# A change to a kernel

A Trainium2 kernel in Tile for eight cores. Each change is traced through the code before it is run; then its result is given, and at the end why.

## The inputs

From the reference program:

~~~python
D_MODEL = 2048
BATCH = 1
SEQ = 256
DEPTH = 1
HEAD_DIM = 128
N_HEADS = D_MODEL // HEAD_DIM
N_HEADS_FOX = N_HEADS // 2
N_HEADS_DIL = N_HEADS - N_HEADS_FOX
D_FOX = N_HEADS_FOX * HEAD_DIM
D_DIL = N_HEADS_DIL * HEAD_DIM
D_MIX = D_FOX + D_DIL
SPLIT_SIZES = (D_FOX, D_FOX, D_FOX, N_HEADS_FOX, D_DIL, D_DIL, D_DIL)
SPLIT_POINTS = tuple(int(s) for s in np.cumsum(SPLIT_SIZES)[:-1])
N_IN = int(sum(SPLIT_SIZES))
D_FF = 4 * D_MODEL
Q_BLOCK = 128
DIL_PATTERNS = ((128, 1), (512, 4), (2048, 16))
DIL_BLOCK = 128
REL_BUCKETS = 32
REL_MAX_DISTANCE = 2048
NORM_EPS = 1e-6
NEG_INF = -1e30
kernel_name = "hymba_fox_dilated_hybrid"
_drawn_inputs = setup_float32
def setup_float32(seed: int = 0) -> dict:
    key = jax.random.key(0)
    ks = jax.random.split(key, 12)
    f32 = jnp.float32
    return {
        "x": jax.random.normal(ks[0], (BATCH, SEQ, D_MODEL), f32),
        "norm1_g": 1.0 + 0.02 * jax.random.normal(ks[1], (DEPTH, D_MODEL), f32),
        "w_in": jax.random.normal(ks[2], (DEPTH, D_MODEL, N_IN), f32) * D_MODEL ** -0.5,
        "forget_b": jax.random.uniform(ks[3], (DEPTH, N_HEADS_FOX), f32, 1.0, 4.0),
        "rel_bias": 0.5 * jax.random.normal(ks[4], (REL_BUCKETS, N_HEADS_DIL), f32),
        "outnorm_a_g": 1.0 + 0.02 * jax.random.normal(ks[5], (DEPTH, D_FOX), f32),
        "outnorm_b_g": 1.0 + 0.02 * jax.random.normal(ks[6], (DEPTH, D_DIL), f32),
        "w_out": jax.random.normal(ks[7], (DEPTH, D_MIX, D_MODEL), f32) * D_MIX ** -0.5,
        "norm2_g": 1.0 + 0.02 * jax.random.normal(ks[8], (DEPTH, D_MODEL), f32),
        "w_mlp_in": jax.random.normal(ks[9], (DEPTH, D_MODEL, D_FF), f32) * D_MODEL ** -0.5,
        "w_mlp_out": jax.random.normal(ks[10], (DEPTH, D_FF, D_MODEL), f32) * D_FF ** -0.5,
        "final_norm_g": 1.0 + 0.02 * jax.random.normal(ks[11], (D_MODEL,), f32),
    }
def setup_float32(seed=0):
    import zlib
    import numpy as np
    out = dict(_drawn_inputs(seed))
    spreads = {}
    factors = {'outnorm_a_g': 5.104, 'outnorm_b_g': 5.101, 'norm2_g': 3.784, 'final_norm_g': 2.908}
    for name, (base, spread) in spreads.items():
        noise = np.random.default_rng([zlib.crc32(name.encode()), seed]).standard_normal(out[name].shape)
        drawn = base * np.exp(spread * noise) if base else spread * noise
        out[name] = __import__('jax').numpy.asarray(drawn.astype(out[name].dtype))
    for name, factor in factors.items():
        out[name] = (out[name] * factor).astype(out[name].dtype)
    return out
def setup_inputs():
    return {k: jnp.asarray(v).astype(jnp.bfloat16) for k, v in setup_float32(0).items()}
~~~

## The kernel

This version passes the check below.

~~~python
import math
import numpy as np
from concourse import mybir
import concourse.bass as bass
BF = mybir.dt.bfloat16
F32 = mybir.dt.float32
AF = mybir.ActivationFunctionType
ALU = mybir.AluOpType
AX = mybir.AxisListType
NEG = -1e30
EPS = 1e-6
NTOEP = 383
def input_shard_spec():
    c = ("core_a", "core_b", "hbm")
    return {
        "w_out": (None, None, c),
        "w_mlp_in": (None, None, c),
        "w_mlp_out": (None, c, None),
        "norm2_g": (None, c),
    }
def _tables():
    dist = 255 - np.arange(NTOEP)
    d = np.maximum(dist.astype(np.float32), np.float32(1.0))
    large = 16 + (np.log(d / np.float32(16)) / np.float32(math.log(2048 / 16)) * np.float32(16)).astype(np.int32)
    bucket = np.where(dist < 16, dist, np.minimum(large, 31))
    n = np.zeros(NTOEP, np.int64)
    for dil in (1, 4, 16):
        n += (dist >= 0) & (dist % dil == 0) & (dist <= 128 * dil)
    bf = mybir.dt.np(BF)
    onehot = np.zeros((35, NTOEP), np.float32)
    for m in range(NTOEP):
        if n[m] > 0:
            onehot[bucket[m], m] = 1.0
            hi = np.float32(np.float32(math.log(n[m])).astype(bf))
            onehot[32, m] = hi
            onehot[33, m] = math.log(n[m]) - hi
        else:
            onehot[32, m] = NEG
        onehot[34, m] = 0.0 if dist[m] >= 0 else NEG
    flags = np.zeros((128, 8, 4), np.float32)
    for r in range(8):
        fox = 1.0 if r < 4 else 0.0
        flags[:32, r, 0] = 1.0 - fox
        flags[32:34, r, 1] = 1.0 - fox
        flags[34, r, 1] = fox
        flags[:, r, 2] = fox
        flags[:, r, 3] = 1.0 - fox
    return onehot.astype(bf), flags
def kernel(tc, ins, outs):
    nc = tc.nc
    ds = bass.ds
    V, S, G, T_, Y = nc.vector, nc.scalar, nc.gpsimd, nc.tensor, nc.sync
    onehot_np, flags_np = _tables()
    onehot_d = nc.inline_tensor(onehot_np, name="onehot_tab")
    flags_d = nc.inline_tensor(flags_np, name="flags_tab")
    out = outs[0][0]
    sync_dep = mybir.DependencyInfo(mybir.DependencyClass.Sync, mybir.DependencyReason.DATA)
    def after(load, ins_):
        tc.add_manual_dep(load.ins, ins_.ins.name, sync_dep, reason="pace the weight stream")
    with (
        tc.sbuf_pool(name="sb", bufs=1) as sb,
        tc.psum_pool(name="ps", bufs=1) as psum,
        tc.manual_schedule(),
    ):
        def bank(tag, shape, dt=F32):
            return psum.tile(shape, dt, name=f"ps{tag}", tag=tag)
        Yall = [[sb.tile([128, 8, 128], BF, name=f"yall{t}{h}") for h in range(2)] for t in range(2)]
        Hall = [[sb.tile([128, 8, 128], BF, name=f"hall{t}{j}") for j in range(2)] for t in range(2)]
        Sall = [sb.tile([128, 8, 1], F32, name=f"sall{t}") for t in range(2)]
        S2all = [sb.tile([128, 8, 1], F32, name=f"s2all{t}") for t in range(2)]
        slots = [[sb.tile([128, 8, 64], BF, name=f"slots{t}{n}") for n in range(4)] for t in range(2)]
        xres = [sb.tile([128, 256], BF, name=f"xres{t}") for t in range(2)]
        fing = [sb.tile([128, 8, 256], BF, name=f"fing{t}") for t in range(2)]
        wf = sb.tile([128, 8, 16], BF, name="wf")
        shared = [wf[:]] + [a[:] for l in (*Yall, *Hall, Sall, S2all, *slots, xres, fing) for a in l]
        x = sb.tile([128, 2, 2048], BF, name="x")
        xr = ins["x"][0].rearrange("(t p) d -> p t d", p=128)
        rows = sb.tile([16, 128], BF, name="rows")
        rows2 = sb.tile([18, 128], BF, name="rows2")
        oneh = sb.tile([35, NTOEP], BF, name="oneh")
        flags8 = sb.tile([128, 8, 4], F32, name="flags8")
        rb8 = sb.tile([32, 8], BF, name="rb8")
        fb8 = sb.tile([128, 8], BF, name="fb8")
        wz = sb.tile([128, 512], BF, name="wz")
        V.memset(wz[:], 0.0)
        S.dma_start(out=x[:, 0, 0:1024], in_=xr[:, 0, 0:1024])
        Y.dma_start(out=rows[:], in_=ins["norm1_g"][0].rearrange("(c p) -> c p", p=128))
        S.dma_start(out=x[:, 0, 1024:2048], in_=xr[:, 0, 1024:2048])
        S.preload_act_table_set("natural_log_exp_and_others")
        wi = ins["w_in"][0].rearrange("(c p) n -> p c n", p=128)
        pid = Y.partition_id()
        base = pid * 256 + (pid // 4) * 2056
        w = sb.tile([128, 16, 3, 256], BF, name="w")
        def load_w(c0, c1):
            for c in range(c0, c1):
                src_ = wi[:, c, ds(base, 256)]
                row, one = [list(d) for d in src_.ap]
                Y.dma_start(out=w[:, c, :, :], in_=bass.AP(src_.tensor, src_.offset, [row, [1024, 3], one]))
        load_w(0, 2)
        wfm = sb.tile([128, 16], BF, name="wfm")
        Y.dma_start(out=wfm[:].rearrange("p (c h) -> p c h", h=8),
                    in_=ins["w_in"][0][ds(pid * 256, 256), 3072:3080].rearrange("(c p) h -> p c h", p=128))
        Y.dma_start(out=x[:, 1, :], in_=xr[:, 1, :])
        load_w(2, 4)
        load_w(4, 8)
        S.dma_start(out=rows2[0:8, :], in_=ins["outnorm_a_g"][0].rearrange("(c p) -> c p", p=128))
        S.dma_start(out=rows2[8:16, :], in_=ins["outnorm_b_g"][0].rearrange("(c p) -> c p", p=128))
        S.dma_start(out=rows2[16:18, :], in_=ins["norm2_g"][0].rearrange("(c p) -> c p", p=128))
        S.dma_start(out=fb8[:], in_=ins["forget_b"][0:1, :].to_broadcast([128, 8]))
        vid = V.partition_id()
        vquad = (vid % 4) * 2
        w1 = sb.tile([128, 16, 1024], BF, name="w1")
        wo = sb.tile([128, 16, 256], BF, name="wo")
        w2 = sb.tile([128, 8, 2048], BF, name="w2")
        gfin = sb.tile([128, 256], BF, name="gfin")
        wor = ins["w_out"][0].rearrange("(c p) n -> p c n", p=128)
        w1r = ins["w_mlp_in"][0].rearrange("(c p) n -> p c n", p=128)
        w1_order = [c for j in range(2) for c in range(j, 16, 2)]
        w1_next = [0]
        def load_w1(k, gate=None):
            for _ in range(k):
                if w1_next[0] == 16:
                    return
                c = w1_order[w1_next[0]]
                w1_next[0] += 1
                ld = Y.dma_start(out=w1[:, c, :], in_=w1r[:, c, :])
                if gate is not None:
                    after(ld, gate)
                    gate = None
        ident = sb.tile([128, 128], BF, name="ident")
        anti = sb.tile([128, 128], BF, name="anti")
        ntri = sb.tile([128, 256], BF, name="ntri")
        blk = sb.tile([128, 128], F32, name="blk")
        ones = sb.tile([128, 1], BF, name="ones")
        onef = sb.tile([128, 128], F32, name="onef")
        epst = sb.tile([128, 1], F32, name="epst")
        tvw = sb.tile([35, 2], BF, name="tvw")
        flags = sb.tile([128, 4], F32, name="flags")
        V.memset(epst[:], EPS)
        V.memset(ones[:], 1.0)
        V.memset(tvw[:], 0.0)
        G.memset(ident[:], 1.0)
        G.affine_select(out=ident[:], in_=ident[:], pattern=[[1, 128]], compare_op=ALU.is_equal, fill=0.0, base=0, channel_multiplier=-1)
        G.dma_start(out=flags8[:], in_=flags_d[:, :, :])
        G.dma_start(out=rb8[:], in_=ins["rel_bias"][:, :])
        G.dma_start(out=oneh[:], in_=onehot_d[:, :])
        G.memset(anti[:], 1.0)
        G.affine_select(out=anti[:], in_=anti[:], pattern=[[1, 128]], compare_op=ALU.is_equal, fill=0.0, base=-127, channel_multiplier=1)
        G.memset(onef[:], 1.0)
        G.memset(ntri[:], -1.0)
        G.affine_select(out=ntri[:], in_=ntri[:], pattern=[[1, 256]], compare_op=ALU.is_ge, fill=0.0, base=0, channel_multiplier=-1)
        G.memset(blk[:], 1.0)
        blkv = blk[:].rearrange("p (b k) -> p b k", k=8)
        G.affine_select(out=blkv, in_=blkv, pattern=[[-8, 16], [0, 8]], compare_op=ALU.is_ge, fill=0.0, base=0, channel_multiplier=1)
        G.affine_select(out=blkv, in_=blkv, pattern=[[8, 16], [0, 8]], compare_op=ALU.is_ge, fill=0.0, base=7, channel_multiplier=-1)
        def keep_warm(k, tag, n=128):
            warm = bank(tag, [128, 512])
            for _ in range(k):
                T_.matmul(warm[:, 0:n], lhsT=wz[:, 0:128], rhs=wz[:, 0:n], start=True, stop=True)
        with tc.collective(replica_groups=[list(range(8))], shared_outs=shared, sems=25) as cc:
            sems = iter(cc.sems)
            sem = {k: next(sems) for k in
                   ["wf"] + [f"y{t}{h}" for t in range(2) for h in range(2)] + [f"h{t}{j}" for t in range(2) for j in range(2)]
                   + [f"{a}{t}" for a in ("sy", "sx", "xr", "fin") for t in range(2)]
                   + [f"s{t}{n}" for t in range(2) for n in range(4)]}
            def gather(dst, src_, key):
                cc.remote_dma_broadcast_einops(dst, src_, remote_sem=sem[key], repeat="R p f -> S p R f")
            def arrive(dst, key):
                cc.wait_inc(sem[key], 16, acquire=[dst])
            gv = sb.tile([128, 16], F32, name="gv")
            gv2 = sb.tile([128, 18], F32, name="gv2")
            g2 = gv2[:, 16:18]
            go = sb.tile([128, 2], F32, name="go")
            gtmp = sb.tile([128, 2], F32, name="gtmp")
            fb = sb.tile([128, 2], F32, name="fb")
            tv = sb.tile([2, 2, NTOEP], BF, name="tv")
            tb = sb.tile([128, 2, 2, 256], BF, name="tb")
            junk = sb.tile([128, 2048], BF, name="junk")
            junkv = sb.tile([128, 2048], BF, name="junkv")
            hT = [[sb.tile([128, 4, 128], BF, name=f"hT{t}{b}") for b in range(4)] for t in range(2)]
            r1 = [sb.tile([128, 1], F32, name=f"r1{t}") for t in range(2)]
            rs2 = [sb.tile([128, 2, 128], F32, name=f"rs2{t}") for t in range(2)]
            lhi = sb.tile([128, 2, 2, 128], BF, name="lhi")
            llo = sb.tile([128, 2, 2, 128], BF, name="llo")
            pTs = {}
            def tr(t, b, tag):
                pT = pTs[t, b] = bank(tag, [128, 4, 128], BF)
                for i in range(4):
                    c = b * 4 + i
                    T_.transpose(pT[:, i, :], x[:, t, c * 128:(c + 1) * 128], ident[:])
            def trV(t, b):
                V.tensor_tensor(hT[t][b][:], pTs[t, b][:], gv[:, b * 4:b * 4 + 4].unsqueeze(2).to_broadcast([128, 4, 128]), ALU.mult)
            def trS(t, b):
                for i in range(4):
                    S.activation(hT[t][b][:, i, :], pTs[t, b][:, i, :], AF.Copy, scale=gv[:, 4 * b + i:4 * b + i + 1])
            def rstd(t, st):
                S.activation(r1[t][:], st[:], AF.Ln, bias=epst[:], scale=1.0 / 2048)
                S.activation(r1[t][:], r1[t][:], AF.Exp, scale=-0.5)
            scale = 128 ** -0.5
            dg = [sb.tile([128, 128], F32, name=f"dg{t}") for t in range(2)]
            prs = {}
            def rs_diag(t):
                V.tensor_scalar(dg[t][:], ident[:], r1[t][:], None, ALU.mult)
            def rs_mm(t, tag):
                prs[t] = bank(tag, [128, 128])
                T_.matmul(prs[t][:], lhsT=onef[:], rhs=dg[t][:], start=True, stop=True)
            def rs_cp(t):
                V.tensor_copy(rs2[t][:, 1 - t, :], prs[t][:])
                V.tensor_scalar(rs2[t][:, t, :], prs[t][:], scale, None, ALU.mult)
            z = sb.tile([128, 2, 2], F32, name="z")
            az = sb.tile([128, 2, 2], F32, name="az")
            pzf = [None]
            def forget_mm(tag):
                pz = pzf[0] = bank(tag, [128, 2, 8])
                arrive(wf[:], "wf")
                for t in range(2):
                    for c in range(16):
                        T_.matmul(pz[:, t, :], lhsT=hT[t][c // 4][:, c % 4, :], rhs=wf[:, c // 2, (c % 2) * 8:(c % 2) * 8 + 8],
                                  start=c == 0 and t == 0, stop=c == 15, skip_group_check=True)
            def forget_z():
                for t in range(2):
                    V.scalar_tensor_tensor(z[:, t, :], pzf[0][:, t, ds(vquad, 2)], r1[t][:], fb[:], ALU.mult, ALU.add)
                S.activation(az[:], z[:], AF.Abs)
                S.activation(az[:], az[:], AF.Exp, scale=-1.0)
                S.activation(az[:], az[:], AF.Ln, bias=1.0)
                V.scalar_tensor_tensor(z[:], z[:], 0.0, az[:], ALU.min, ALU.subtract)
                V.tensor_scalar(z[:], z[:], flags[:, 2:3], None, ALU.mult)
            def forget(t, E):
                lfb = z[:, t, :].unsqueeze(2).to_broadcast([128, 2, 128])
                E.tensor_copy(lhi[:, t, :, :], lfb)
                E.tensor_tensor(llo[:, t, :, :], lfb, lhi[:, t, :, :], ALU.subtract)
            pqk, pv = {}, {}
            def qkv(t, c):
                if c == 0:
                    pqk[t] = bank(f"A{t}", [128, 2, 2, 128])
                    pv[t] = bank(f"B{t}", [128, 256])
                hc = hT[t][c // 4][:, c % 4, :]
                for s in range(2):
                    for hh in range(2):
                        T_.matmul(pqk[t][:, hh, s if t == 0 else 1 - s, :], lhsT=w[:, c, s, hh * 128:hh * 128 + 128], rhs=hc,
                                  start=(c == 0 and s == 0 and hh == 0), stop=c == 15, skip_group_check=True)
                T_.matmul(pv[t][:], lhsT=hc, rhs=w[:, c, 2, :], start=c == 0, stop=c == 15, skip_group_check=True)
            pss = {}
            def bias_tb(t):
                L = 128 * (t + 1)
                ps = pss[t] = bank(f"C{t}", [128, 2, L])
                off = 0 if t else 128
                for hh in range(2):
                    for l in range(2):
                        T_.matmul(ps[:, hh, :], lhsT=anti[:], rhs=tb[:, hh, l, off:off + L], start=hh == 0 and l == 0, stop=False, skip_group_check=True)
            def bias_f(t):
                L = 128 * (t + 1)
                for hh in range(2):
                    for lt in (lhi, llo):
                        T_.matmul(pss[t][:, hh, :], lhsT=lt[:, 0, hh, :], rhs=ntri[:, 0:L], start=False, stop=False, skip_group_check=True)
                        if t:
                            T_.matmul(pss[t][:, hh, 128:256], lhsT=lt[:, 1, hh, :], rhs=ntri[:, 0:128], start=False, stop=False, skip_group_check=True)
            QK = sb.tile([128, 2, 4, 128], BF, name="QK")
            vv = sb.tile([128, 2, 256], BF, name="vv")
            def qk_out(t, hh):
                V.tensor_tensor(QK[:, hh, 2 * t:2 * t + 2, :], pqk[t][:, hh, :, :], rs2[t][:], ALU.mult)
            def v_out(t):
                S.activation(vv[:, t, :], pv[t][:], AF.Copy, scale=r1[t][:])
            P = [sb.tile([128, 2, 128 * (t + 1)], BF, name=f"P{t}") for t in range(2)]
            rsum = [sb.tile([128, 2], F32, name=f"rsum{t}") for t in range(2)]
            PT = {}
            pps = {}
            pys = {}
            yg = [sb.tile([128, 2, 128], BF, name=f"yg{t}") for t in range(2)]
            ysq = [sb.tile([128, 2, 128], BF, name=f"ysq{t}") for t in range(2)]
            def score_mm(t, hh):
                L = 128 * (t + 1)
                T_.matmul(pss[t][:, hh, :], lhsT=QK[:, hh, 3 * t, :], rhs=QK[:, hh, 1:2 + t, :].rearrange("p a b -> p (a b)"),
                          start=False, stop=True, skip_group_check=True)
            def softmax(t, hh):
                nm = sb.tile([128, 1], F32, name=f"nm{t}{hh}")
                V.tensor_reduce(nm[:], pss[t][:, hh, :], AX.X, ALU.max, negate=True)
                S.activation(P[t][:, hh, :], pss[t][:, hh, :], AF.Exp, bias=nm[:], accum_out=rsum[t][:, hh:hh + 1])
            def pnorm(t, hh):
                V.reciprocal(rsum[t][:, hh:hh + 1], rsum[t][:, hh:hh + 1])
                V.tensor_scalar(P[t][:, hh, :], P[t][:, hh, :], rsum[t][:, hh:hh + 1], None, ALU.mult)
            def probs_mm(t, hh):
                pp = pps[t, hh] = bank(f"T{hh}", [128, t + 1, 128], BF)
                for kb in range(t + 1):
                    T_.transpose(pp[:, kb, :], P[t][:, hh, kb * 128:(kb + 1) * 128], ident[:])
            def probs_cp(t, hh):
                PT[t, hh] = sb.tile([128, t + 1, 128], BF, name=f"PT{t}{hh}")
                V.tensor_copy(PT[t, hh][:], pps[t, hh][:])
            def pvs(t, hh):
                py = pys[t, hh] = bank(f"{'AB'[hh]}{t}", [128, 128])
                for kb in range(t + 1):
                    T_.matmul(py[:], lhsT=vv[:, kb, hh * 128:(hh + 1) * 128], rhs=PT[t, hh][:, kb, :], start=kb == 0, stop=kb == t)
                S.activation(yg[t][:, hh, :], py[:], AF.Copy, scale=go[:, hh:hh + 1])
                gather(Yall[t][hh][:], yg[t][:, hh, :], f"y{t}{hh}")
            def ysquare(t, hh):
                S.activation(ysq[t][:, hh, :], pys[t, hh][:], AF.Square)
            def ystat(t):
                pst = bank("T0", [128, 1])
                for hh in range(2):
                    T_.matmul(pst[:], lhsT=ysq[t][:, hh, :], rhs=ones[:], start=hh == 0, stop=hh == 1)
                sty = sb.tile([128, 1], F32, name=f"sty{t}")
                last = S.activation(sty[:], pst[:], AF.Copy)
                gather(Sall[t][:], sty[:], f"sy{t}")
                return last
            keep_warm(7, "C1", 512)
            V.tensor_scalar(tvw[0:32, :], rb8[:, ds(vquad, 2)], flags8[0:32, ds(vid, 1), 0:1].rearrange("p a b -> p (a b)"), None, ALU.mult)
            V.tensor_copy(flags[:], flags8[:, ds(vid, 1), :].rearrange("p a b -> p (a b)"))
            V.tensor_scalar(tvw[:], tvw[:], flags[0:35, 1:2], None, ALU.add)
            pg = bank("C0", [128, 16], BF)
            T_.transpose(pg[:], rows[:], ident[0:16, 0:16])
            V.tensor_copy(gv[:], pg[:])
            gather(wf[:], wfm[:], "wf")
            tr(0, 0, "T0")
            tr(0, 1, "T1")
            tr(0, 2, "A1")
            tr(0, 3, "B1")
            trV(0, 0)
            trS(0, 1)
            ptv = bank("C1", [2, NTOEP])
            T_.matmul(ptv[:], lhsT=tvw[:], rhs=oneh[:], start=True, stop=True)
            trV(0, 2)
            S.activation(tv[:, 0, :], ptv[:], AF.Copy)
            V.tensor_tensor(tv[:, 1, :], ptv[:], tv[:, 0, :], ALU.subtract)
            trS(0, 3)
            load_w(8, 10)
            for h in range(2):
                for l in range(2):
                    s0 = tv[h:h + 1, l, 0:256]
                    Y.dma_start(out=tb[:, h, l, :], in_=bass.AP(s0.tensor, s0.offset, [list(s0.ap[0]), [1, 128], [1, 256]]))
            load_w(10, 16)
            for g in range(4):
                Y.dma_start(out=wo[:, 4 * g:4 * g + 4, :], in_=wor[:, 4 * g:4 * g + 4, :])
            load_w1(2)
            for c in range(0, 2):
                qkv(0, c)
            pg2 = bank("C0", [128, 18], BF)
            T_.transpose(pg2[:], rows2[:], ident[0:18, 0:18])
            V.tensor_copy(gv2[:], pg2[:])
            V.tensor_scalar(gtmp[:], gv2[:, ds(vquad + 8, 2)], flags[:, 3:4], None, ALU.mult)
            V.scalar_tensor_tensor(go[:], gv2[:, ds(vquad, 2)], flags[:, 2:3], gtmp[:], ALU.mult, ALU.add)
            V.tensor_copy(fb[:], fb8[:, ds(vquad, 2)])
            st0 = sb.tile([128, 1], F32, name="st0")
            st1 = sb.tile([128, 1], F32, name="st1")
            tr(1, 0, "T0")
            trV(1, 0)
            tr(1, 1, "T1")
            trS(1, 1)
            qkv(0, 2)
            qkv(0, 3)
            tr(1, 2, "T0")
            trV(1, 2)
            tr(1, 3, "T1")
            trS(1, 3)
            V.scalar_tensor_tensor(junkv[:], x[:, 1, :], 1.0, x[:, 1, :], ALU.mult, ALU.mult, accum_out=st1[:])
            S.activation(junk[:], x[:, 0, :], AF.Square, accum_out=st0[:])
            rstd(0, st0)
            rstd(1, st1)
            rs_diag(0)
            rs_diag(1)
            qkv(0, 4)
            qkv(1, 0)
            qkv(0, 5)
            qkv(1, 1)
            qkv(0, 6)
            qkv(1, 2)
            qkv(0, 7)
            qkv(1, 3)
            qkv(0, 8)
            qkv(1, 4)
            qkv(0, 9)
            forget_mm("T0")
            bias_tb(0)
            qkv(0, 10)
            qkv(1, 5)
            rs_mm(0, "C1")
            rs_cp(0)
            forget_z()
            qkv(0, 11)
            rs_mm(1, "T1")
            rs_cp(1)
            forget(0, V)
            forget(1, G)
            qkv(0, 12)
            bias_tb(1)
            qkv(0, 13)
            qkv(0, 14)
            bias_f(0)
            qkv(0, 15)
            qk_out(0, 0)
            v_out(0)
            qk_out(0, 1)
            qkv(1, 6)
            score_mm(0, 0)
            softmax(0, 0)
            qkv(1, 7)
            score_mm(0, 1)
            softmax(0, 1)
            qkv(1, 8)
            bias_f(1)
            qkv(1, 9)
            pnorm(0, 0)
            probs_mm(0, 0)
            probs_cp(0, 0)
            qkv(1, 10)
            qkv(1, 11)
            pnorm(0, 1)
            pvs(0, 0)
            ysquare(0, 0)
            probs_mm(0, 1)
            probs_cp(0, 1)
            qkv(1, 12)
            qkv(1, 13)
            pvs(0, 1)
            ysquare(0, 1)
            qkv(1, 14)
            qkv(1, 15)
            qk_out(1, 0)
            v_out(1)
            last_y0 = ystat(0)
            load_w1(2, last_y0)
            score_mm(1, 0)
            qk_out(1, 1)
            softmax(1, 0)
            score_mm(1, 1)
            softmax(1, 1)
            keep_warm(4, "A0")
            pnorm(1, 0)
            probs_mm(1, 0)
            probs_cp(1, 0)
            pnorm(1, 1)
            pvs(1, 0)
            ysquare(1, 0)
            rab = [sb.tile([128, 2], F32, name=f"rab{t}") for t in range(2)]
            xa = [sb.tile([128, 2, 128], BF, name=f"xa{t}") for t in range(2)]
            xb = [sb.tile([128, 2, 128], BF, name=f"xb{t}") for t in range(2)]
            hp = [sb.tile([128, 2, 128], BF, name=f"hp{t}") for t in range(2)]
            x1s = [sb.tile([128, 256], BF, name=f"x1{t}") for t in range(2)]
            sx = [sb.tile([128, 1], F32, name=f"sx{t}") for t in range(2)]
            po, px = {}, {}
            def wout_mm(t, hh):
                arrive(Yall[t][hh][:], f"y{t}{hh}")
                if hh == 0:
                    po[t] = [bank("C0", [128, 2, 128]), bank("C1", [128, 2, 128])]
                for r in range(8):
                    T_.matmul(po[t][r // 4][:], lhsT=Yall[t][hh][:, r, :], rhs=wo[:, r * 2 + hh, :],
                              start=(r % 4 == 0 and hh == 0), stop=(r % 4 == 3 and hh == 1))
            def wout_stat(t):
                arrive(Sall[t][:], f"sy{t}")
                V.reduce_sum(rab[t][:], Sall[t][:].rearrange("p (a b) o -> p a (b o)", a=2), AX.X)
                S.activation(rab[t][:], rab[t][:], AF.Ln, bias=epst[:], scale=1.0 / 1024)
                S.activation(rab[t][:], rab[t][:], AF.Exp, scale=-0.5)
            def wout_x(t):
                for j in range(2):
                    S.activation(xa[t][:, j, :], po[t][0][:, j, :], AF.Copy, scale=rab[t][:, 0:1])
                    V.scalar_tensor_tensor(xb[t][:, j, :], po[t][1][:, j, :], rab[t][:, 1:2], x[:, t, ds(vid * 256 + j * 128, 128)], ALU.mult, ALU.add)
            def wout_t(t):
                for j in range(2):
                    p = px[t, j] = bank(f"T{j}", [128, 128])
                    T_.matmul(p[:], lhsT=xa[t][:, j, :], rhs=ident[:], start=True, stop=False)
                    T_.matmul(p[:], lhsT=xb[t][:, j, :], rhs=ident[:], start=False, stop=True)
                last = V.tensor_scalar(hp[t][:, 0, :], px[t, 0][:], g2[:, 0:1], None, ALU.mult)
                S.activation(hp[t][:, 1, :], px[t, 1][:], AF.Copy, scale=g2[:, 1:2])
                for j in range(2):
                    gather(Hall[t][j][:], hp[t][:, j, :], f"h{t}{j}")
                return last
            def wout_r(t):
                V.tensor_tensor(x1s[t][:], xa[t][:].rearrange("p a b -> p (a b)"), xb[t][:].rearrange("p a b -> p (a b)"), ALU.add)
                S.activation(junk[:, 0:256], x1s[t][:], AF.Square, accum_out=sx[t][:])
                gather(S2all[t][:], sx[t][:], f"sx{t}")
                cc.remote_dma_broadcast_einops(xres[t][:], x1s[t][:], remote_sem=sem[f"xr{t}"], rearrange="R (S a) b -> S (a R) b")
            uT = [[sb.tile([128, 4, 128], BF, name=f"uT{t}{b}") for b in range(2)] for t in range(2)]
            q2 = [sb.tile([128, 1], F32, name=f"q2{t}") for t in range(2)]
            pu = {}
            def mlp_in(t, j, bs=(0, 1), cs=range(8)):
                if j == 0 and 0 in bs and 0 in cs:
                    for b in range(2):
                        pu[t, b] = bank(f"{'AB'[b]}{t}", [128, 4, 128])
                if 0 in bs and 0 in cs:
                    arrive(Hall[t][j][:], f"h{t}{j}")
                for cc_ in cs:
                    c = 2 * cc_ + j
                    for b in bs:
                        for f in range(4):
                            T_.matmul(pu[t, b][:, f, :], lhsT=w1[:, c, (4 * b + f) * 128:(4 * b + f + 1) * 128], rhs=Hall[t][j][:, cc_, :],
                                      start=(c == 0 and f == 0), stop=c == 15, skip_group_check=True)
            def relu2(t, b):
                rr = sb.tile([128, 4, 128], BF, name=f"rr{t}{b}")
                S.activation(rr[:], pu[t, b][:], AF.Relu)
                V.tensor_tensor(uT[t][b][:], rr[:], rr[:], ALU.mult)
            def mlp_norm(t):
                arrive(S2all[t][:], f"sx{t}")
                V.reduce_sum(q2[t][:], S2all[t][:].rearrange("p a o -> p (a o)"), AX.X)
                V.tensor_scalar(q2[t][:], q2[t][:], 1.0 / 2048, EPS, ALU.mult, ALU.add)
                V.reciprocal(q2[t][:], q2[t][:])
            wout_mm(0, 0)
            wout_stat(0)
            probs_mm(1, 1)
            probs_cp(1, 1)
            pvs(1, 1)
            ysquare(1, 1)
            wout_mm(0, 1)
            wout_x(0)
            last_y1 = ystat(1)
            load_w1(2, last_y1)
            last_h0 = wout_t(0)
            load_w1(4, last_h0)
            wout_r(0)
            wout_stat(1)
            wout_mm(1, 0)
            wout_mm(1, 1)
            wout_x(1)
            mlp_in(0, 0, cs=range(0, 2))
            last_h1 = wout_t(1)
            load_w1(16, last_h1)
            wout_r(1)
            w2r = ins["w_mlp_out"][0].rearrange("(j p) n -> p j n", p=128)
            for f in range(8):
                for g in range(2):
                    Y.dma_start(out=w2[:, f, g * 1024:(g + 1) * 1024], in_=w2r[:, f, g * 1024:(g + 1) * 1024])
            gf = ins["final_norm_g"][0:1]
            Y.dma_start(out=gfin[:], in_=bass.AP(gf.tensor, gf.offset, [[0, 16], [256, 8], [1, 256]]))
            mlp_in(0, 0, cs=range(2, 8))
            mlp_in(1, 0)
            mlp_norm(0)
            mlp_norm(1)
            mlp_in(0, 1)
            relu2(0, 0)
            relu2(0, 1)
            mlp_in(1, 1, (0,))
            relu2(1, 0)
            mlp_in(1, 1, (1,))
            relu2(1, 1)
            part = [[sb.tile([128, 512], BF, name=f"part{t}{n}") for n in range(4)] for t in range(2)]
            w2v = w2[:].rearrange("p f (q x) -> p f q x", q=8)
            def out_mm(t, n, f, pm):
                T_.matmul(pm[:].rearrange("p (q b) -> p q b", q=8), lhsT=uT[t][f // 4][:, f % 4, :], rhs=w2v[:, f, :, n * 64:(n + 1) * 64], start=f == 0, stop=f == 7)
            def out_evac(t, n, pm):
                if n % 2:
                    V.tensor_scalar(part[t][n][:], pm[:], q2[t][:], None, ALU.mult)
                else:
                    S.activation(part[t][n][:], pm[:], AF.Copy, scale=q2[t][:])
                cc.remote_dma_broadcast_einops(slots[t][n][:], part[t][n][:], remote_sem=sem[f"s{t}{n}"], rearrange="R (S a) (q b) -> S (a q) R b", sizes={"q": 8})
            xg = [sb.tile([128, 256], F32, name=f"xg{t}") for t in range(2)]
            ssq = [sb.tile([128, 2], F32, name=f"ssq{t}") for t in range(2)]
            fin = [sb.tile([128, 256], BF, name=f"fin{t}") for t in range(2)]
            pfin = {}
            def fin_sum(t, n, n0, n1, tag):
                if n == n0:
                    pfin[t] = bank(tag, [128, (n1 - n0) * 64])
                if n == 0:
                    arrive(xres[t][:], f"xr{t}")
                arrive(slots[t][n][:], f"s{t}{n}")
                o = pfin[t][:, (n - n0) * 64:(n - n0 + 1) * 64]
                T_.matmul(o, lhsT=ident[:], rhs=xres[t][:, n * 64:(n + 1) * 64], start=n == n0, stop=False, skip_group_check=True)
                for r in range(8):
                    T_.matmul(o, lhsT=ident[:], rhs=slots[t][n][:, r, :], start=False, stop=r == 7, skip_group_check=True)
                if n == n1 - 1:
                    k = 0 if n0 == 0 else 1
                    S.activation(junk[:, 512 + n0 * 64:512 + n1 * 64], pfin[t][:], AF.Square, accum_out=ssq[t][:, k:k + 1])
                    V.tensor_tensor(xg[t][:, n0 * 64:n1 * 64], pfin[t][:], gfin[:, n0 * 64:n1 * 64], ALU.mult)
            def fin_norm(t, ks, tag):
                pz = bank(tag, [128, 1])
                for k in range(ks):
                    T_.matmul(pz[:], lhsT=blk[:], rhs=ssq[t][:, k:k + 1], start=k == 0, stop=k == ks - 1)
                rz = sb.tile([128, 1], F32, name=f"rz{t}")
                S.activation(rz[:], pz[:], AF.Ln, bias=epst[:], scale=1.0 / 2048)
                S.activation(rz[:], rz[:], AF.Exp, scale=-0.5)
                V.tensor_scalar(fin[t][:], xg[t][:], rz[:], None, ALU.mult)
                gather(fing[t][:], fin[t][:], f"fin{t}")
            def fin_store(t):
                arrive(fing[t][:], f"fin{t}")
                o0 = out[t * 128:t * 128 + 1, 0:256]
                Y.dma_start(out=bass.AP(o0.tensor, o0.offset, [[256, 128], [16 * 2048, 8], [1, 256]]), in_=fing[t][:])
            tags0 = ("C0", "C1", "T0", "T1")
            pm0 = [bank(tags0[n], [128, 512]) for n in range(4)]
            for f in range(8):
                for n in range(4):
                    out_mm(0, n, f, pm0[n])
            for n in range(4):
                out_evac(0, n, pm0[n])
            tags1 = ("A0", "B0", "A1", "B1")
            for n in range(4):
                pm = bank(tags1[n], [128, 512])
                for f in range(8):
                    out_mm(1, n, f, pm)
                    if n == 2 and f == 3:
                        fin_sum(1, 0, 0, 3, "T0")
                    if n == 3 and f == 3:
                        fin_sum(1, 1, 0, 3, "T0")
                out_evac(1, n, pm)
                if n == 1:
                    for m in range(4):
                        fin_sum(0, m, 0, 4, "C0")
                if n == 2:
                    fin_norm(0, 1, "C1")
                    fin_store(0)
            fin_sum(1, 2, 0, 3, "T0")
            keep_warm(6, "A0")
            fin_sum(1, 3, 3, 4, "T1")
            fin_norm(1, 2, "C0")
            fin_store(1)
~~~

## The check

Each version is built for the chip and then run in the instruction-level simulator with its race detector on. The run must end, and the outputs must be finite and agree with the reference within bounds. A version can fail by a data race, a semaphore race, a deadlock, NaN or inf, wrong values, a read of memory that it has not written, or a refusal by the build. The simulator fills memory that was never written with NaN and refuses most reads of bytes that still belong to an earlier tile. Tile gives a tile its slot at its first write; tiles of one tag take their slots in the order in which the code first writes them, while other ready work may be reordered; a deadlock over slots is found when the kernel is built. The race detector takes semaphore waits and drains, with what follows from them, as order. Queue order serves between TensorE's matmuls and transposes, except in the row-tile case below; on another engine it does not order a compute instruction's write after an earlier compute instruction's read, whatever the distance. It also counts as data races, when nothing orders them, two engines on one PSUM bank and 32-partition quadrant, reads included; two matmuls from different row tiles of one tiling mode into one bank and quadrant; and two Pool instructions in which different Q7 cores both read or both write the same 16 partitions, the cores being counted from each operand's start partition. A wait on an engine's compute instruction covers its earlier compute instructions. Most reads of SBUF or PSUM bytes last written under another tensor's name are refused, padding included.

## Change 1, to the kernel above

~~~diff
--- before.py
+++ after.py
@@ -241,20 +241,18 @@
                                   start=(c == 0 and s == 0 and hh == 0), stop=c == 15, skip_group_check=True)
                 T_.matmul(pv[t][:], lhsT=hc, rhs=w[:, c, 2, :], start=c == 0, stop=c == 15, skip_group_check=True)
             pss = {}
-            def bias_tb(t):
+            def bias_tb(t, hh):
                 L = 128 * (t + 1)
-                ps = pss[t] = bank(f"C{t}", [128, 2, L])
+                ps = pss[t, hh] = bank(f"C{hh}", [128, L])
                 off = 0 if t else 128
-                for hh in range(2):
-                    for l in range(2):
-                        T_.matmul(ps[:, hh, :], lhsT=anti[:], rhs=tb[:, hh, l, off:off + L], start=hh == 0 and l == 0, stop=False, skip_group_check=True)
-            def bias_f(t):
+                for l in range(2):
+                    T_.matmul(ps[:], lhsT=anti[:], rhs=tb[:, hh, l, off:off + L], start=l == 0, stop=False, skip_group_check=True)
+            def bias_f(t, hh):
                 L = 128 * (t + 1)
-                for hh in range(2):
-                    for lt in (lhi, llo):
-                        T_.matmul(pss[t][:, hh, :], lhsT=lt[:, 0, hh, :], rhs=ntri[:, 0:L], start=False, stop=False, skip_group_check=True)
-                        if t:
-                            T_.matmul(pss[t][:, hh, 128:256], lhsT=lt[:, 1, hh, :], rhs=ntri[:, 0:128], start=False, stop=False, skip_group_check=True)
+                for lt in (lhi, llo):
+                    T_.matmul(pss[t, hh][:], lhsT=lt[:, 0, hh, :], rhs=ntri[:, 0:L], start=False, stop=False, skip_group_check=True)
+                    if t:
+                        T_.matmul(pss[t, hh][:, 128:256], lhsT=lt[:, 1, hh, :], rhs=ntri[:, 0:128], start=False, stop=False, skip_group_check=True)
             QK = sb.tile([128, 2, 4, 128], BF, name="QK")
             vv = sb.tile([128, 2, 256], BF, name="vv")
             def qk_out(t, hh):
@@ -270,12 +268,12 @@
             ysq = [sb.tile([128, 2, 128], BF, name=f"ysq{t}") for t in range(2)]
             def score_mm(t, hh):
                 L = 128 * (t + 1)
-                T_.matmul(pss[t][:, hh, :], lhsT=QK[:, hh, 3 * t, :], rhs=QK[:, hh, 1:2 + t, :].rearrange("p a b -> p (a b)"),
+                T_.matmul(pss[t, hh][:], lhsT=QK[:, hh, 3 * t, :], rhs=QK[:, hh, 1:2 + t, :].rearrange("p a b -> p (a b)"),
                           start=False, stop=True, skip_group_check=True)
             def softmax(t, hh):
                 nm = sb.tile([128, 1], F32, name=f"nm{t}{hh}")
-                V.tensor_reduce(nm[:], pss[t][:, hh, :], AX.X, ALU.max, negate=True)
-                S.activation(P[t][:, hh, :], pss[t][:, hh, :], AF.Exp, bias=nm[:], accum_out=rsum[t][:, hh:hh + 1])
+                V.tensor_reduce(nm[:], pss[t, hh][:], AX.X, ALU.max, negate=True)
+                S.activation(P[t][:, hh, :], pss[t, hh][:], AF.Exp, bias=nm[:], accum_out=rsum[t][:, hh:hh + 1])
             def pnorm(t, hh):
                 V.reciprocal(rsum[t][:, hh:hh + 1], rsum[t][:, hh:hh + 1])
                 V.tensor_scalar(P[t][:, hh, :], P[t][:, hh, :], rsum[t][:, hh:hh + 1], None, ALU.mult)
@@ -322,12 +320,11 @@
             S.activation(tv[:, 0, :], ptv[:], AF.Copy)
             V.tensor_tensor(tv[:, 1, :], ptv[:], tv[:, 0, :], ALU.subtract)
             trS(0, 3)
-            load_w(8, 10)
+            load_w(8, 16)
             for h in range(2):
                 for l in range(2):
                     s0 = tv[h:h + 1, l, 0:256]
                     Y.dma_start(out=tb[:, h, l, :], in_=bass.AP(s0.tensor, s0.offset, [list(s0.ap[0]), [1, 128], [1, 256]]))
-            load_w(10, 16)
             for g in range(4):
                 Y.dma_start(out=wo[:, 4 * g:4 * g + 4, :], in_=wor[:, 4 * g:4 * g + 4, :])
             load_w1(2)
@@ -361,75 +358,58 @@
             qkv(1, 0)
             qkv(0, 5)
             qkv(1, 1)
-            qkv(0, 6)
-            qkv(1, 2)
-            qkv(0, 7)
-            qkv(1, 3)
-            qkv(0, 8)
-            qkv(1, 4)
-            qkv(0, 9)
+            for c in range(6, 10):
+                qkv(0, c)
             forget_mm("T0")
-            bias_tb(0)
             qkv(0, 10)
-            qkv(1, 5)
-            rs_mm(0, "C1")
+            qkv(0, 11)
+            rs_mm(0, "C0")
+            rs_mm(1, "C1")
+            forget_z()
             rs_cp(0)
-            forget_z()
-            qkv(0, 11)
-            rs_mm(1, "T1")
             rs_cp(1)
             forget(0, V)
             forget(1, G)
-            qkv(0, 12)
-            bias_tb(1)
-            qkv(0, 13)
-            qkv(0, 14)
-            bias_f(0)
-            qkv(0, 15)
+            for c in range(12, 16):
+                qkv(0, c)
             qk_out(0, 0)
             v_out(0)
             qk_out(0, 1)
-            qkv(1, 6)
+            bias_tb(0, 0)
+            bias_f(0, 0)
+            bias_tb(0, 1)
+            bias_f(0, 1)
             score_mm(0, 0)
             softmax(0, 0)
-            qkv(1, 7)
+            qkv(1, 2)
             score_mm(0, 1)
             softmax(0, 1)
-            qkv(1, 8)
-            bias_f(1)
-            qkv(1, 9)
+            qkv(1, 3)
+            qkv(1, 4)
             pnorm(0, 0)
             probs_mm(0, 0)
             probs_cp(0, 0)
-            qkv(1, 10)
-            qkv(1, 11)
+            qkv(1, 5)
             pnorm(0, 1)
             pvs(0, 0)
             ysquare(0, 0)
             probs_mm(0, 1)
             probs_cp(0, 1)
-            qkv(1, 12)
-            qkv(1, 13)
+            qkv(1, 6)
             pvs(0, 1)
             ysquare(0, 1)
-            qkv(1, 14)
-            qkv(1, 15)
+            qkv(1, 7)
+            qkv(1, 8)
+            last_y0 = ystat(0)
+            load_w1(2, last_y0)
+            for hh in range(2):
+                bias_tb(1, hh)
+                bias_f(1, hh)
+            for c in range(9, 16):
+                qkv(1, c)
             qk_out(1, 0)
             v_out(1)
-            last_y0 = ystat(0)
-            load_w1(2, last_y0)
-            score_mm(1, 0)
             qk_out(1, 1)
-            softmax(1, 0)
-            score_mm(1, 1)
-            softmax(1, 1)
-            keep_warm(4, "A0")
-            pnorm(1, 0)
-            probs_mm(1, 0)
-            probs_cp(1, 0)
-            pnorm(1, 1)
-            pvs(1, 0)
-            ysquare(1, 0)
             rab = [sb.tile([128, 2], F32, name=f"rab{t}") for t in range(2)]
             xa = [sb.tile([128, 2, 128], BF, name=f"xa{t}") for t in range(2)]
             xb = [sb.tile([128, 2, 128], BF, name=f"xb{t}") for t in range(2)]
@@ -440,7 +420,7 @@
             def wout_mm(t, hh):
                 arrive(Yall[t][hh][:], f"y{t}{hh}")
                 if hh == 0:
-                    po[t] = [bank("C0", [128, 2, 128]), bank("C1", [128, 2, 128])]
+                    po[t] = [bank(("A0", "C0")[t], [128, 2, 128]), bank(("B0", "C1")[t], [128, 2, 128])]
                 for r in range(8):
                     T_.matmul(po[t][r // 4][:], lhsT=Yall[t][hh][:, r, :], rhs=wo[:, r * 2 + hh, :],
                               start=(r % 4 == 0 and hh == 0), stop=(r % 4 == 3 and hh == 1))
@@ -449,25 +429,53 @@
                 V.reduce_sum(rab[t][:], Sall[t][:].rearrange("p (a b) o -> p a (b o)", a=2), AX.X)
                 S.activation(rab[t][:], rab[t][:], AF.Ln, bias=epst[:], scale=1.0 / 1024)
                 S.activation(rab[t][:], rab[t][:], AF.Exp, scale=-0.5)
-            def wout_x(t):
-                for j in range(2):
-                    S.activation(xa[t][:, j, :], po[t][0][:, j, :], AF.Copy, scale=rab[t][:, 0:1])
-                    V.scalar_tensor_tensor(xb[t][:, j, :], po[t][1][:, j, :], rab[t][:, 1:2], x[:, t, ds(vid * 256 + j * 128, 128)], ALU.mult, ALU.add)
-            def wout_t(t):
-                for j in range(2):
-                    p = px[t, j] = bank(f"T{j}", [128, 128])
-                    T_.matmul(p[:], lhsT=xa[t][:, j, :], rhs=ident[:], start=True, stop=False)
-                    T_.matmul(p[:], lhsT=xb[t][:, j, :], rhs=ident[:], start=False, stop=True)
-                last = V.tensor_scalar(hp[t][:, 0, :], px[t, 0][:], g2[:, 0:1], None, ALU.mult)
-                S.activation(hp[t][:, 1, :], px[t, 1][:], AF.Copy, scale=g2[:, 1:2])
-                for j in range(2):
-                    gather(Hall[t][j][:], hp[t][:, j, :], f"h{t}{j}")
-                return last
+            def wout_xa(t):
+                S.activation(xa[t][:], po[t][0][:], AF.Copy, scale=rab[t][:, 0:1])
+            def wout_xb(t, j):
+                V.scalar_tensor_tensor(xb[t][:, j, :], po[t][1][:, j, :], rab[t][:, 1:2], x[:, t, ds(vid * 256 + j * 128, 128)], ALU.mult, ALU.add)
+            def wout_t(t, j):
+                p = px[t, j] = bank(f"T{j}", [128, 128])
+                T_.matmul(p[:], lhsT=xa[t][:, j, :], rhs=ident[:], start=True, stop=False)
+                T_.matmul(p[:], lhsT=xb[t][:, j, :], rhs=ident[:], start=False, stop=True)
+            def wout_h(t, j):
+                if j:
+                    i = S.activation(hp[t][:, 1, :], px[t, 1][:], AF.Copy, scale=g2[:, 1:2])
+                else:
+                    i = V.tensor_scalar(hp[t][:, 0, :], px[t, 0][:], g2[:, 0:1], None, ALU.mult)
+                gather(Hall[t][j][:], hp[t][:, j, :], f"h{t}{j}")
+                return i
             def wout_r(t):
                 V.tensor_tensor(x1s[t][:], xa[t][:].rearrange("p a b -> p (a b)"), xb[t][:].rearrange("p a b -> p (a b)"), ALU.add)
                 S.activation(junk[:, 0:256], x1s[t][:], AF.Square, accum_out=sx[t][:])
                 gather(S2all[t][:], sx[t][:], f"sx{t}")
                 cc.remote_dma_broadcast_einops(xres[t][:], x1s[t][:], remote_sem=sem[f"xr{t}"], rearrange="R (S a) b -> S (a R) b")
+            wout_mm(0, 0)
+            score_mm(1, 0)
+            softmax(1, 0)
+            score_mm(1, 1)
+            softmax(1, 1)
+            wout_mm(0, 1)
+            wout_stat(0)
+            pnorm(1, 0)
+            wout_xa(0)
+            probs_mm(1, 0)
+            wout_xb(0, 0)
+            probs_cp(1, 0)
+            wout_t(0, 0)
+            wout_xb(0, 1)
+            pvs(1, 0)
+            last_h0 = wout_h(0, 0)
+            wout_t(0, 1)
+            last_h0 = wout_h(0, 1)
+            pnorm(1, 1)
+            probs_mm(1, 1)
+            probs_cp(1, 1)
+            ysquare(1, 0)
+            pvs(1, 1)
+            ysquare(1, 1)
+            ystat(1)
+            wout_r(0)
+            load_w1(4, last_h0)
             uT = [[sb.tile([128, 4, 128], BF, name=f"uT{t}{b}") for b in range(2)] for t in range(2)]
             q2 = [sb.tile([128, 1], F32, name=f"q2{t}") for t in range(2)]
             pu = {}
@@ -492,25 +500,17 @@
                 V.reduce_sum(q2[t][:], S2all[t][:].rearrange("p a o -> p (a o)"), AX.X)
                 V.tensor_scalar(q2[t][:], q2[t][:], 1.0 / 2048, EPS, ALU.mult, ALU.add)
                 V.reciprocal(q2[t][:], q2[t][:])
-            wout_mm(0, 0)
-            wout_stat(0)
-            probs_mm(1, 1)
-            probs_cp(1, 1)
-            pvs(1, 1)
-            ysquare(1, 1)
-            wout_mm(0, 1)
-            wout_x(0)
-            last_y1 = ystat(1)
-            load_w1(2, last_y1)
-            last_h0 = wout_t(0)
-            load_w1(4, last_h0)
-            wout_r(0)
-            wout_stat(1)
             wout_mm(1, 0)
             wout_mm(1, 1)
-            wout_x(1)
+            wout_stat(1)
+            wout_xa(1)
+            wout_xb(1, 0)
+            wout_xb(1, 1)
             mlp_in(0, 0, cs=range(0, 2))
-            last_h1 = wout_t(1)
+            wout_t(1, 0)
+            wout_t(1, 1)
+            wout_h(1, 0)
+            last_h1 = wout_h(1, 1)
             load_w1(16, last_h1)
             wout_r(1)
             w2r = ins["w_mlp_out"][0].rearrange("(j p) n -> p j n", p=128)
@@ -539,11 +539,15 @@
                     V.tensor_scalar(part[t][n][:], pm[:], q2[t][:], None, ALU.mult)
                 else:
                     S.activation(part[t][n][:], pm[:], AF.Copy, scale=q2[t][:])
+                send_part(t, n)
+            def send_part(t, n):
                 cc.remote_dma_broadcast_einops(slots[t][n][:], part[t][n][:], remote_sem=sem[f"s{t}{n}"], rearrange="R (S a) (q b) -> S (a q) R b", sizes={"q": 8})
             xg = [sb.tile([128, 256], F32, name=f"xg{t}") for t in range(2)]
             ssq = [sb.tile([128, 2], F32, name=f"ssq{t}") for t in range(2)]
             fin = [sb.tile([128, 256], BF, name=f"fin{t}") for t in range(2)]
             pfin = {}
+            gfs = sb.tile([128, 256], F32, name="gfs")
+            V.tensor_scalar(gfs[:], gfin[:], math.sqrt(2048.0), None, ALU.mult)
             def fin_sum(t, n, n0, n1, tag):
                 if n == n0:
                     pfin[t] = bank(tag, [128, (n1 - n0) * 64])
@@ -557,15 +561,15 @@
                 if n == n1 - 1:
                     k = 0 if n0 == 0 else 1
                     S.activation(junk[:, 512 + n0 * 64:512 + n1 * 64], pfin[t][:], AF.Square, accum_out=ssq[t][:, k:k + 1])
-                    V.tensor_tensor(xg[t][:, n0 * 64:n1 * 64], pfin[t][:], gfin[:, n0 * 64:n1 * 64], ALU.mult)
+                    V.tensor_tensor(xg[t][:, n0 * 64:n1 * 64], pfin[t][:], gfs[:, n0 * 64:n1 * 64], ALU.mult)
             def fin_norm(t, ks, tag):
                 pz = bank(tag, [128, 1])
                 for k in range(ks):
                     T_.matmul(pz[:], lhsT=blk[:], rhs=ssq[t][:, k:k + 1], start=k == 0, stop=k == ks - 1)
                 rz = sb.tile([128, 1], F32, name=f"rz{t}")
-                S.activation(rz[:], pz[:], AF.Ln, bias=epst[:], scale=1.0 / 2048)
-                S.activation(rz[:], rz[:], AF.Exp, scale=-0.5)
-                V.tensor_scalar(fin[t][:], xg[t][:], rz[:], None, ALU.mult)
+                G.tensor_scalar(rz[:], pz[:], 2048 * EPS, -0.5, ALU.add, ALU.pow)
+                V.tensor_scalar(fin[t][:, 0:128], xg[t][:, 0:128], rz[:], None, ALU.mult)
+                S.activation(fin[t][:, 128:256], xg[t][:, 128:256], AF.Copy, scale=rz[:])
                 gather(fing[t][:], fin[t][:], f"fin{t}")
             def fin_store(t):
                 arrive(fing[t][:], f"fin{t}")
@@ -578,16 +582,25 @@
                     out_mm(0, n, f, pm0[n])
             for n in range(4):
                 out_evac(0, n, pm0[n])
-            tags1 = ("A0", "B0", "A1", "B1")
+            tags1 = ("A0", "B0", "A1")
             for n in range(4):
-                pm = bank(tags1[n], [128, 512])
-                for f in range(8):
-                    out_mm(1, n, f, pm)
-                    if n == 2 and f == 3:
-                        fin_sum(1, 0, 0, 3, "T0")
-                    if n == 3 and f == 3:
-                        fin_sum(1, 1, 0, 3, "T0")
-                out_evac(1, n, pm)
+                if n < 3:
+                    pm = bank(tags1[n], [128, 512])
+                    for f in range(8):
+                        out_mm(1, n, f, pm)
+                        if n == 2 and f == 3:
+                            fin_sum(1, 0, 0, 3, "T0")
+                    out_evac(1, n, pm)
+                else:
+                    pmh = [bank(tag, [128, 4, 64]) for tag in ("B1", "A0")]
+                    for f in range(8):
+                        for k in range(2):
+                            T_.matmul(pmh[k][:], lhsT=uT[1][f // 4][:, f % 4, :], rhs=w2v[:, f, 4 * k:4 * k + 4, 192:256], start=f == 0, stop=f == 7)
+                        if f == 3:
+                            fin_sum(1, 1, 0, 3, "T0")
+                    S.activation(part[1][3][:, 0:256].rearrange("p (q b) -> p q b", q=4), pmh[0][:], AF.Copy, scale=q2[1][:])
+                    V.tensor_scalar(part[1][3][:, 256:512].rearrange("p (q b) -> p q b", q=4), pmh[1][:], q2[1][:], None, ALU.mult)
+                    send_part(1, 3)
                 if n == 1:
                     for m in range(4):
                         fin_sum(0, m, 0, 4, "C0")
@@ -595,7 +608,7 @@
                     fin_norm(0, 1, "C1")
                     fin_store(0)
             fin_sum(1, 2, 0, 3, "T0")
-            keep_warm(6, "A0")
+            keep_warm(6, "B0")
             fin_sum(1, 3, 3, 4, "T1")
             fin_norm(1, 2, "C0")
             fin_store(1)
~~~

### Trace

1. Hunks in order.
- `bias_tb`/`bias_f` take `hh`. Scores become `pss[t, hh]` of `[128, L]` in tags `C0`/`C1`, where they were one tile of tag `C{t}`.
- `score_mm` and `softmax` index `pss[t, hh]`.
- `load_w(8, 16)` is merged ahead of the `tb` loads.
- The qkv interleave is reordered. `rs_mm` uses `C0`/`C1`, both biases move, `keep_warm(4, "A0")` goes, and `ystat(0)` is issued earlier.
- `po[0]` moves to `A0`/`B0`, and `po[1]` stays in `C0`/`C1`.
- `wout_x` and `wout_t` are split into `wout_xa`, `wout_xb`, `wout_t` and `wout_h`. Head work of t=1 is interleaved, and the `load_w1(2, last_y1)` call goes.
- t=1 output projection calls are rearranged to match.
- `send_part` and a new tile `gfs` (`[128, 256]` F32, 1 KiB per partition) are added.
- `xg` is built from `gfs`. `fin_norm` replaces Ln/Exp by `G.tensor_scalar(rz[:], pz[:], ...)` and splits `fin` between V and S.
- The last output block n=3 is split into `pmh` in `B1` and `A0`, and the final `keep_warm` uses `B0`.

2. Score banks. Does the start flag still clear only what it should? `bias_tb(0, 0)` writes `[128, 128]` fp32 in `C0`, with `start=l == 0` on its first matmul; `bias_tb(0, 1)` does the same in `C1`. The Trainium skill's PSUM page says `first_mm` clears the bits of the whole 2 KiB bank, and each group now owns its bank. For t=1, L=256 is 1024 B, inside 2 KiB. `bias_f(1, hh)` adds `ntri[:, 0:256]` over the whole row, then `ntri[:, 0:128]` on columns 128:256, all with `start=False`. `score_mm` closes the group with `stop=True`. The accumulated values are the same sums, so this closes at `start=l == 0`.

3. Tags `C0`/`C1` before the first score. The order of `C0` tiles is `pg`, `pg2`, `prs[0]`, `pss[0,0]`, `pss[1,0]`, `po[1][0]`, `pm0[0]`, `pfin[0]`, final `pz`. `prs[0]` is read by `rs_cp(0)` before `qkv(0, 12)`, and `bias_tb(0, 0)` comes after `qkv(0, 15)`. `pss[0,0]` is last read by the Exp in `softmax(0, 0)`, whose input `score_mm(0, 0)` precedes `bias_tb(1, 0)` on TensorE. `C1` runs `keep_warm`, `ptv`, `prs[1]`, `pss[0,1]`, `pss[1,1]`, `po[1][1]`, `pm0[1]`, `pz` of t=0. No tile waits on a later instruction of its own readers.

4. Does `bias_f(0, 0)` read `lhi`/`llo` that exist? `forget(0, V)` and `forget(1, G)` stand before `qkv(0, 12)`. `forget_z` now precedes `rs_cp(0)`; it reads `pzf`, `r1`, `fb` and `flags`, not `rs2`. `forget(1, G)` reads `z` in SBUF and writes SBUF only, so that Pool use touches no PSUM.

5. The Y queue. `tb` now loads after `w` chunks 8 to 15, and its first reader is `bias_tb(0, 0)` after `qkv(0, 15)`. Does `Y` block on anything TensorE must release? The `tb` loads need `tv`, from `ptv`, which is written before the qkv loop. `load_w1` counts are 2, 2, 4 and then `load_w1(16, last_h1)`, which returns when `w1_next[0] == 16`. That gives 2+2+4+8 = 16 chunks, so every chunk still has a writer.

6. The t=0 output projection in `A0`/`B0`. `A0` held `pqk[0]`, then `pys[0,0]`, whose readers are the Copy in `pvs(0, 0)` and `ysquare(0, 0)`, both before `wout_mm(0, 0)`. `po[0]` opens at hh=0, r=0 and r=4 and closes at hh=1, r=3 and r=7. `score_mm(1, *)` between them writes `C0`/`C1` only. So nothing clears the open groups of `po[0]`.

7. Interleaved tail through `T0`/`T1`. `T0` runs `pps[1,0]`, `px[0,0]`, then `pst` of t=1. VectorE runs `pnorm(1, 0)`, `wout_xb(0, 0)`, `probs_cp(1, 0)`, `wout_xb(0, 1)`, `wout_h(0, 0)`. TensorE runs `probs_mm(1, 0)`, `wout_t(0, 0)`, `pvs(1, 0)`, `wout_t(0, 1)`. Could `wout_t(0, 0)` wait for a slot freed only after it? Its slot is freed by `probs_cp(1, 0)`, which needs `probs_mm(1, 0)`, earlier on TensorE. `T1` runs `px[0,1]`, freed by `wout_h(0, 1)`, then `pps[1,1]`. ScalarE runs `wout_xa(0)`, the Copy of `pvs(1, 0)`, then `wout_h(0, 1)`. Every wait points back, so no cycle appears.

8. `wout_xa` writes both halves of `xa[t]` in one activation from `po[t][0][:]`, both `[128, 2, 128]`. `wout_h` sends j=0 and j=1 under `h{t}0` and `h{t}1`, once each. `ystat(1)` sends `sy1` before `wout_stat(1)` arrives on it. Semaphore counts are unchanged, with 16 expected per key.

9. `gfs` is written by `V.tensor_scalar(gfs[:], gfin[:], math.sqrt(2048.0), None, ALU.mult)`. `gfin` was loaded by the `Y.dma_start` before `mlp_in(0, 0, cs=range(2, 8))`, so the source has a writer under that name. The algebra holds: (S + 2048·EPS)^-0.5 · sqrt(2048) equals (S/2048 + EPS)^-0.5.

10. The split n=3 block. `pmh[0]` covers q 0 to 3 into `part[1][3][:, 0:256]`, and `pmh[1]` covers q 4 to 7 into 256:512. Each is 256 fp32 columns, inside a bank. The `A0` slot was freed by `out_evac(1, 0, pm)`, since n=0 is even and S read it. `w2v[:, f, 4 * k:4 * k + 4, 192:256]` gives 4 by 64 columns. `keep_warm(6, "B0")` follows the evacuation of n=1. This closes.

11. Operands of the new `fin_norm` line: `pz = bank(tag, [128, 1])` comes from `psum.tile` inside `bank`, so it lies in PSUM, written by `T_.matmul(pz[:], lhsT=blk[:], ...)`. The new reader is `G.tensor_scalar(rz[:], pz[:], 2048 * EPS, -0.5, ALU.add, ALU.pow)`, and `G` is `nc.gpsimd`. Is that read legal? The Trainium skill's PSUM page says GpSimd has no PSUM port at all and that an op there with a PSUM operand fails the back end's verifier. No copy of `pz` to SBUF stands in between. `nc.gpsimd` names the engine outright, so no engine choice can move the instruction to VectorE or ScalarE. The line is reached for t=0 with tag `C1` at n=2 and for t=1 with tag `C0`. This is not closed.

12. The rest of `fin_norm` is `V.tensor_scalar` on columns 0:128 and `S.activation` on 128:256. They write disjoint halves of `fin[t]`, with `rz` an SBUF scalar; the gather reads both halves. No second fault appears there.

13. Weighing. The score, projection and slot changes trace through without a race or a cycle. The one fault is the Pool instruction with a PSUM source. It depends on no schedule, it is in the instruction stream on every core, and it is met while the kernel is built, before any value or race can be observed. The forecast is a refusal by the build at `G.tensor_scalar(rz[:], pz[:], ...)`.

Verdict before the run: the build refuses it (chance of passing: 3 in 100).

### Result

The version was refused by the build.

~~~text
AssertionError: tensor_scalar on nc.gpsimd: op0=add and op1=pow must each be one of bypass, add, subtract, mult, max, min, is_equal, is_gt, is_ge, is_le, is_lt, the Pool engine's TENSOR_SCALAR op set (neuron-cc: NCC_IXCG966 "Instruction engine check failed (Pool)"; a bit-vector op pair is a Vector-engine-only form there, NCC_IBIR766). not_equal and the bit-vector ops run on nc.vector.tensor_scalar; divide, pow, mod and abs_max on neither engine's tensor_scalar
~~~

## Trying a fix

The assertion refuses `op1=pow` for `tensor_scalar` on `nc.gpsimd`: `pow` is outside Pool's printed op set, while `op0=add` is inside it. Change 1 brought this in with `G.tensor_scalar(rz[:], pz[:], 2048 * EPS, -0.5, ALU.add, ALU.pow)`. Step 11 faults the same line for its PSUM source `pz`, a separate fault that this message does not name and that also has to go. Moving the line to VectorE cures only the second, since the message puts `pow` on neither engine's `tensor_scalar`. A repair must give `rz` = (S + 2048·EPS)^-0.5 because `gfs` already carries sqrt(2048). VectorE can read `pz` and add 2048·EPS into SBUF; ScalarE then takes Ln and Exp with scale -0.5. No other printed line uses `ALU.pow` or gives Pool a PSUM operand.

~~~diff
--- before.py
+++ after.py
@@ -568,5 +568,7 @@
                     T_.matmul(pz[:], lhsT=blk[:], rhs=ssq[t][:, k:k + 1], start=k == 0, stop=k == ks - 1)
                 rz = sb.tile([128, 1], F32, name=f"rz{t}")
-                G.tensor_scalar(rz[:], pz[:], 2048 * EPS, -0.5, ALU.add, ALU.pow)
+                V.tensor_scalar(rz[:], pz[:], 2048 * EPS, None, ALU.add)
+                S.activation(rz[:], rz[:], AF.Ln)
+                S.activation(rz[:], rz[:], AF.Exp, scale=-0.5)
                 V.tensor_scalar(fin[t][:, 0:128], xg[t][:, 0:128], rz[:], None, ALU.mult)
                 S.activation(fin[t][:, 128:256], xg[t][:, 128:256], AF.Copy, scale=rz[:])
~~~

Both engines may read or write these operands, and add, Ln and Exp are forms the kernel already uses. The three steps run in a chain over `rz`, which Tile orders, and add no tile. The algebra matches `gfs`. Space stays near 205,000 of about 212,800 bytes per partition. The remaining risk is a fault that the early refusal hid, in the reordered score banks or the split last block; the traced slot order shows none. Chance of passing: 86 in 100.

The patched version passed the check.

The run confirms that the refusal is gone and that no later fault was hidden; it was not run on a chip. The patch cures both defects of the line, the `pow` and the PSUM read, and keeps `gfs` and the split of `fin`. It gives up the single Pool instruction: VectorE and ScalarE do the work. "forms the kernel already uses" is not exact for Ln: each earlier Ln passes a bias, `bias=epst[:]` or, in `forget_z`, `bias=1.0`. No other place needs mending.

## Why change 1 failed

A Pool `tensor_scalar` takes both of its ops from a fixed set, as the message states, and the check is made while the kernel is built. The second rule comes from the Trainium skill's PSUM page: GpSimd cannot access PSUM. Before the change, ScalarE took Ln and Exp here, so no power op was needed, and ScalarE may read PSUM.

On a chip. The build refuses this version, so no program exists and nothing reaches a chip.

The trace in hindsight. Step 11 picked the right instruction and a real bar, the PSUM operand, but not the one reported. The trace never tested the ALU ops against Pool's set, so the forecast of a refusal at this line held with only part of its reason.

Step 13's "The one fault" is wrong: the line holds two. The patched version has neither. The rest of change 1 stands in it and passed, which supports steps 2 to 10 and 12.

To carry over. When a change moves arithmetic to a `tensor_scalar` on `nc.gpsimd`, check each ALU op against the Pool op set as well as whether any operand lies in PSUM.
